# A change to a kernel

A Trainium2 kernel in raw Bass for eight cores. Each change is traced through the code before it is run; then its result is given, and at the end why.

## The inputs

From the reference program:

~~~python
D_MODEL = 2048
BATCH = 2
SEQ = 4096
DEPTH = 1
HEAD_DIM = 128
ATTN_WIDTH = D_MODEL // 2
CONV_WIDTH = D_MODEL - ATTN_WIDTH
N_Q_HEADS = ATTN_WIDTH // HEAD_DIM
N_KV_HEADS = max(1, N_Q_HEADS // 4)
KV_WIDTH = N_KV_HEADS * HEAD_DIM
WINDOW = 128
BLOCK = 128
CONV_K = 3
D_FF = ((8 * D_MODEL // 3 + 255) // 256) * 256
EPS = 1e-6
NEG_INF = -1e30
SPLIT_SIZES = (ATTN_WIDTH, KV_WIDTH, KV_WIDTH, CONV_WIDTH, CONV_WIDTH, CONV_WIDTH)
IN_WIDTH = sum(SPLIT_SIZES)
def setup_inputs(seed: int = 0) -> dict:
    key = jax.random.key(seed)
    ks = jax.random.split(key, 17)
    f32 = jnp.float32
    nrm = lambda k, shape, sc: jax.random.normal(k, shape, f32) * sc
    gain = lambda k, shape: 1.0 + 0.02 * jax.random.normal(k, shape, f32)
    return {
        "x": jax.random.normal(ks[0], (BATCH, SEQ, D_MODEL), f32),
        "attn_norm_w": gain(ks[1], (DEPTH, D_MODEL)),
        "w_in": nrm(ks[2], (DEPTH, D_MODEL, IN_WIDTH), D_MODEL ** -0.5),
        "sink_logits": nrm(ks[3], (DEPTH, N_Q_HEADS), 0.5),
        "mix_conv_w": nrm(ks[4], (DEPTH, CONV_K, CONV_WIDTH), CONV_K ** -0.5),
        "mix_conv_b": nrm(ks[5], (DEPTH, CONV_WIDTH), 0.02),
        "attn_out_norm_w": gain(ks[6], (DEPTH, ATTN_WIDTH)),
        "conv_out_norm_w": gain(ks[7], (DEPTH, CONV_WIDTH)),
        "w_out": nrm(ks[8], (DEPTH, D_MODEL, D_MODEL), D_MODEL ** -0.5),
        "ffn_norm_w": gain(ks[9], (DEPTH, D_MODEL)),
        "w_gate": nrm(ks[10], (DEPTH, D_MODEL, D_FF), D_MODEL ** -0.5),
        "w_up": nrm(ks[11], (DEPTH, D_MODEL, D_FF), D_MODEL ** -0.5),
        "ffn_conv_w": nrm(ks[12], (DEPTH, CONV_K, D_FF), CONV_K ** -0.5),
        "ffn_conv_b": nrm(ks[13], (DEPTH, D_FF), 0.02),
        "w_down": nrm(ks[14], (DEPTH, D_FF, D_MODEL), D_FF ** -0.5),
        "final_norm_w": gain(ks[15], (D_MODEL,)),
    }
~~~

## The kernel

This version passes the check below. Parts that the changes do not touch are left out, as marked.

~~~python
import numpy as np
import concourse.bass as bass
import concourse.mybir as mybir
from concourse.bass_utils import run_bass_kernel_spmd
F32 = mybir.dt.float32
BF16 = mybir.dt.bfloat16
AF = mybir.ActivationFunctionType
ALU = mybir.AluOpType
D = 2048
S = 4096
NB = 2
TOK = 1024
HALO = 129
EXT = TOK + 2 * HALO
NQ = TOK + 2
DFF = 5632
NCH = DFF // 128
GRP = 11
NGRP = NCH // GRP
INW = 4608
EPS = 1e-6
MASK = 1.0e30
NPAR = 282
SMALL = 0
A0 = 2688
XRES = A0
H2T = XRES + 65664
MIXT = H2T + 32832
REST = MIXT + 32832
ARENA = REST + 78476
H1T = A0
QT = H1T + 41024
KT = QT + 16416
VTOK = KT + 5632
SQ = VTOK + 5632
RSTDBC = SQ + 16416
SBUF = RSTDBC + 5120
assert SBUF + 3080 <= RSTDBC + 8208
R1BC = RSTDBC + 8208
assert R1BC + 5136 <= MIXT
KRAW = SQ
VRAW = KRAW + 10256
assert VRAW + 11264 <= R1BC
NXB = 12
WBUF = REST
R2 = REST + 32768
UBUF = R2
CUBUF = UBUF + 4116
YCV = CUBUF + 4116
R1SQ = YCV + 4104
PBUF = R2 + 16452
PN = PBUF + 3080
PT = PN + 2304
BIAS2 = PT + 1536
Q9 = BIAS2 + 1032
BIAST = Q9 + 32
KMASK = BIAST + 6144
SQC = KMASK + 520
assert SQC + 12312 <= ARENA
ACC1 = R2
SQX = ACC1 + 5632
LN1 = SQX
assert SQX + 3 * 2568 <= PBUF
ACT0 = MIXT
WDB = ACT0 + 45056
GBUF = WDB + 22528
ABUF = GBUF + 4108
R2BC = ABUF + 4104
SEG = 342
GUB = REST + 49152
assert R2BC + 4104 <= GUB
SM_IDENT = 0
SM_ONES = 256
SM_PAR = 512
SM_ST = 1640
SM_HF = 2144
SM_EPS = 2152
SM_ONESF = 2160
SEGX = [(0, 640), (640, 642)]
KP = [0, 320, 640, 961]
KN = [320, 320, 321, 321]
VT = [[0, 1, 2, 3, 4], [5, 6, 7, 8, 9, 10]]
W_BLOCKS = [128 * hh for hh in range(8)]
for _g in range(8):
    W_BLOCKS += [3584 + 128 * _g, 2560 + 128 * _g, 1536 + 128 * _g]
NSEG = 3 * len(W_BLOCKS)
NATT = 66
NL = 258
AO = 8
P_AW, P_CW, P_MW0, P_MW1, P_MW2, P_MB, P_SINK, P_FW0 = 0, 8, 16, 24, 32, 40, 48, 56
P_FW1, P_FW2, P_FB = P_FW0 + 44, P_FW0 + 88, P_FW0 + 132
ST_MIN, ST_DEN, ST_RCP, ST_NSINK, ST_R1 = 0, 3, 6, 9, 19
P_W2, P_WF, P_W1, P_SINK2 = P_FB + 44, P_FB + 60, P_FB + 76, P_FB + 92
OUT_BANK = (4, 0)
GATE_BANK = 4
DOWN_BANKS = (2, 3, 7)
PARTS = [(0, 512), (512, 256), (768, 128), (896, 128)]
def _ranges(c0, n):
    out = []
    off = 0
    while n > 0:
        m = min(512, n)
        out.append((c0, m, off))
        c0 += m
        off += m
        n -= m
    return out
def seg_cols(b, k):
    if b < 8 or (b - 8) % 3 == 2:
        return 128 + SEG * k, SEG
    return 127 + (SEG + 1) * k, SEG + 1
def adds_to(p):
    return (p + 1) - 1 - (1 if p >= 16 else 0)
def att(n):
    g, r = n // 33, n % 33
    if r == 32:
        return 4 * g, 9, 8, NL
    return 4 * g + r // 8, r % 8 + 1, 128, 384
def sinks_to(n):
    return sum(1 for q in range(n + 1) if att(q)[1] in (1, 2, 9))
EDGE = {1: (0, 129, 0), 2: (0, 1, 128), 8: (257, 127, 130), 9: (129, 129, 130)}
def edges_to(n):
    return sum(1 for q in range(n + 1) if att(q)[1] in EDGE)
def part_units(p):
    t0, nt = PARTS[p]
    r = 512 // nt
    return [(j * r, r) for j in range(16 // r)]
def slot_count(i):
    return i // 8 + (1 if i % 8 >= 4 else 0)
def gslot(c, k):
    return (2 * c + k + 3) % 6
class Mem:
    def __init__(self, arena, ps):
        self.arena = arena
        self.ps = ps
        cv = self.view
        self.ident = cv(SM_IDENT, [128], BF16)
        self.ones = cv(SM_ONES, [128], BF16)
        self.par = cv(SM_PAR, [NPAR], F32)
        self.st = cv(SM_ST, [126], F32)
        self.hf = cv(SM_HF, [2], F32)
        self.onesf = cv(SM_ONESF, [128], F32)
        self.epsT = cv(SM_EPS, [1], F32)
        self.h1T = cv(H1T, [16, EXT], BF16)
        self.h1flat = cv(H1T, [16 * EXT], BF16)
        self.qT = cv(QT, [8, NQ], BF16)
        self.kT = cv(KT, [2, 1408], BF16)
        self.vtok = cv(VTOK, [11, 256], BF16)
        self.vraw = cv(VRAW, [11, 256], F32)
        self.diag = cv(KRAW, [10, 128], F32)
        self.diag2 = cv(KRAW + 5120, [2], F32)
        self.sq = cv(SQ, [8, NQ], BF16)
        self.rstdbc = cv(RSTDBC, [2, NQ], F32)
        self.r1bc = cv(R1BC, [1284], F32)
        self.kraw = cv(KRAW, [2, EXT], F32)
        self.xb = [cv(MIXT + 2568 * i, [642], F32) for i in range(NXB)]
        self.mixT = cv(MIXT, [16, NQ], BF16)
        self.wob = cv(WBUF, [8, 16, 128], BF16)
        self.wkv = cv(WBUF, [16, 512], BF16)
        self.u_sb = cv(UBUF, [1029], F32)
        self.cu = cv(CUBUF, [1029], F32)
        self.ycv = cv(YCV, [1026], F32)
        self.r1sq = cv(R1SQ, [1029], F32)
        self.bias2 = cv(BIAS2, [2, NL], BF16)
        self.q9 = cv(Q9, [2, 8], BF16)
        self.pf = [cv(PBUF, [385], F32), cv(PBUF + 1540, [385], F32)]
        self.sb = [cv(SBUF, [385], F32), cv(SBUF + 1540, [385], F32)]
        self.pn = [cv(PN + 768 * i, [384], BF16) for i in range(3)]
        self.pt = [cv(PT, [3, 128], BF16), cv(PT + 768, [3, 128], BF16)]
        self.biasT = cv(BIAST, [8, 384], BF16)
        self.kmask = cv(KMASK, [260], BF16)
        self.sqc = cv(SQC, [6, NQ], BF16)
        self.acc1 = cv(ACC1, [1408], F32)
        self.sqx = [cv(SQX + 2568 * i, [642], F32) for i in range(3)]
        self.ln1 = cv(LN1, [1284], F32)
        self.xres = cv(XRES, [16, NQ], F32)
        self.h2T = cv(H2T, [16, NQ], BF16)
        self.sqt = cv(GBUF, [NQ], F32)
        self.acc = cv(ABUF, [NQ], F32)
        self.r2bc = cv(R2BC, [NQ], F32)
        self.actb = [cv(ACT0, [GRP, 1024], BF16), cv(ACT0 + 22528, [GRP, 1024], BF16)]
        self.gub = cv(GUB, [6, 16, 128], BF16)
        self.wdb = [cv(WDB, [GRP, 512], BF16), cv(WDB + 11264, [GRP, 512], BF16), cv(ACT0, [GRP, 512], BF16),
                    cv(ACT0 + 11264, [GRP, 512], BF16)]
        self.gbuf = cv(GBUF, [NQ + 1], F32)
        self.abuf = cv(ABUF, [1024], F32)
        self.sq3 = [cv(GBUF, [512], F32), cv(GBUF + 2048, [512], F32)]
        self.acc3 = [cv(ABUF, [512], F32), cv(ABUF + 2048, [512], F32)]
        self.r3bc = [cv(R2BC, [512], F32), cv(R2BC + 2048, [512], F32)]
        self.yt = [None, cv(H2T, [16, 256], F32), cv(H2T + 16384, [16, 128], F32), cv(H2T + 24576, [16, 128], F32)]
    def view(self, off, shape, dtype):
        n = int(np.prod(shape))
        sz = 2 if dtype == BF16 else 4
        assert off % 4 == 0
        w = (n * sz + 3) // 4
        assert off + 4 * w <= ARENA, (off, shape)
        ap = self.arena[:, off // 4: off // 4 + w]
        if dtype == BF16:
            ap = ap.bitcast(BF16)[:, 0:n]
        if len(shape) == 2:
            ap = ap.rearrange("p (a b) -> p a b", a=shape[0], b=shape[1])
        elif len(shape) == 3:
            ap = ap.rearrange("p (a b c) -> p a b c", a=shape[0], b=shape[1], c=shape[2])
        return ap
    def psb(self, bank):
        return self.ps[:, bank * 512:(bank + 1) * 512].bitcast(BF16).rearrange("p (a b) -> p a b", a=8, b=128)
    def thirds(self, bank, lo, n):
        return self.ps[:, bank * 512:(bank + 3) * 512].rearrange("p (a b) -> p a b", a=3, b=512)[:, :, lo:lo + n]
    def sq_conv(self, g):
        return self.sqc[:, g, :] if g < 6 else self.sq[:, g - 6, :]
    def xpart(self, p, dc, r):
        t0, nt = PARTS[p]
        return self.xres[:, dc:dc + r, 1 + t0:1 + t0 + nt]
class Sems:
    def __init__(self, nc):
# ... lines 216 to 253 left out
        self.rcp = s("rcp")
        self.pn = s("pn")
        self.t_mm = s("t_mm")
        self.ptc = s("ptc")
        self.pv_mm = s("pv_mm")
        self.ave = s("ave")
# ... lines 260 to 286 left out
def build_program():
    nc = bass.Bass("TRN2", target_bir_lowering=False)
    dt = {}
    dt["xA"] = nc.dram_tensor("xA", [16, 128, 640], F32, kind="ExternalInput").ap()
    dt["xB"] = nc.dram_tensor("xB", [16, 128, 642], F32, kind="ExternalInput").ap()
    dt["w_kv"] = nc.dram_tensor("w_kv", [8, 128, 1024], F32, kind="ExternalInput").ap()
    dt["w_in"] = nc.dram_tensor("w_in", [36, 128, 2048], F32, kind="ExternalInput").ap()
    dt["w_out"] = nc.dram_tensor("w_out", [16, 128, 2048], F32, kind="ExternalInput").ap()
    dt["w_gate"] = nc.dram_tensor("w_gate", [NCH, 128, 2048], F32, kind="ExternalInput").ap()
    dt["w_up"] = nc.dram_tensor("w_up", [NCH, 128, 2048], F32, kind="ExternalInput").ap()
    dt["w_down"] = nc.dram_tensor("w_down", [16, 128, GRP * 512], F32, kind="ExternalInput").ap()
    dt["xT"] = nc.dram_tensor("xT", [16, 128, NQ], F32, kind="ExternalInput").ap()
    dt["params"] = nc.dram_tensor("params", [128, NPAR], F32, kind="ExternalInput").ap()
    dt["kmask"] = nc.dram_tensor("kmask", [128, 260], F32, kind="ExternalInput").ap()
    dt["hflag"] = nc.dram_tensor("hflag", [128, 2], F32, kind="ExternalInput").ap()
    dt["biast"] = nc.dram_tensor("biast", [128, 8 * 384], F32, kind="ExternalInput").ap()
    dt["bias2"] = nc.dram_tensor("bias2", [8, 2 * NL], F32, kind="ExternalInput").ap()
    dt["ident"] = nc.dram_tensor("ident", [128, 128], F32, kind="ExternalInput").ap()
    dt["y"] = nc.dram_tensor("y", [128, 16 * TOK], F32, kind="ExternalOutput").ap()
    m = Mem(nc.alloc_sbuf_tensor("arena", [128, ARENA // 4], F32), nc.alloc_psum_tensor("ps", [128, 4096], F32))
# ... lines 307 to 342 left out
    e.wait_ge(s.d_out, 16 * 4 * len(PARTS))
def pool_program(e, dt, m, s):
    def load_win(i):
        sl = i % 8
        if i < 6:
            e.wait_ge(s.sq1, 30 if i == 4 else 32)
        elif i < 12:
            e.wait_ge(s.v_mm, 2)
        else:
            e.wait_ge(s.seg_mm, 3 * (i - 11))
        e.dma_start(out=m.wob[:, sl].rearrange("p a b -> p (a b)"), in_=dt["w_in"][W_BLOCKS[i - 4] // 128]).then_inc(s.d_wb[sl], 16)
    def load_wo(dc):
        sl = (36 + dc) % 8
        if dc < 8:
            e.wait_ge(s.seg_mm, 3 * (25 + dc))
        else:
            e.wait_ge(s.o_mm, dc - 7)
        e.dma_start(out=m.wob[:, sl].rearrange("p a b -> p (a b)"), in_=dt["w_out"][dc]).then_inc(s.d_wb[sl], 16)
    def load_gu(h):
        c, k = h // 2, h % 2
        src = dt["w_gate"] if k == 0 else dt["w_up"]
        if h >= 6:
            e.wait_ge(s.g_mm if k == 0 else s.up_mm, c - 2)
        sl = gslot(c, k)
        e.dma_start(out=m.gub[:, sl].rearrange("p a b -> p (a b)"), in_=src[c]).then_inc(s.d_gu[sl], 16)
    def load_wd(k):
        b = k % 2 if k < 14 else k - 12
        if k >= 14:
            e.wait_ge(s.dn_mm, 8 * 12)
        elif k >= 2:
            e.wait_ge(s.dn_mm, 8 * (k - 1))
        e.dma_start(out=m.wdb[b].rearrange("p a b -> p (a b)"), in_=dt["w_down"][k]).then_inc(s.d_wd[b], 16)
    for q in range(8):
        if q >= 2:
            e.wait_ge(s.sq1, 2 * q - 3)
        e.dma_start(out=m.wkv[:, 2 * q:2 * q + 2, :].rearrange("p a b -> p (a b)"), in_=dt["w_kv"][q]).then_inc(s.d_wk[q], 16)
    e.dma_start(out=m.ident, in_=dt["ident"][:, :]).then_inc(s.d_id, 16)
    e.dma_start(out=m.kmask, in_=dt["kmask"][:, :]).then_inc(s.d_km, 16)
    def probabilities(n):
        hq, i, nq, nk = att(n)
        e.wait_ge(s.rcp, n + 1)
        if n >= 3:
            e.wait_ge(s.t_mm, n - 2)
        e.tensor_scalar_mul(out=m.pn[n % 3][0:nq, 0:nk], in0=m.pf[n % 2][0:nq, 0:nk],
                            scalar1=m.st[0:nq, ST_RCP + n % 3:ST_RCP + n % 3 + 1]).then_inc(s.pn, 1)
    for i in range(4, 12):
        load_win(i)
        if i == 6:
            e.dma_start(out=m.biasT.rearrange("p a b -> p (a b)"), in_=dt["biast"][:, :]).then_inc(s.d_bt, 16)
            e.dma_start(out=m.bias2[0:8].rearrange("p a b -> p (a b)"), in_=dt["bias2"][:, :]).then_inc(s.d_b2, 16)
    for x in range(3, NSEG + 1):
        if x % 3 == 0:
            i = 11 + x // 3
            if i < 36:
                load_win(i)
            else:
                load_wo(i - 36)
        if 0 <= x - AO - 1 < NATT:
            probabilities(x - AO - 1)
    for dc in range(8, 16):
        load_wo(dc)
    for h in range(6):
        load_gu(h)
    e.wait_ge(s.o_mm, 16)
    load_wd(0)
    load_wd(1)
    def after_chunk(c):
        for h in range(2 * (c + 3), min(2 * (c + 4), 2 * NCH)):
            load_gu(h)
    for c in range(GRP):
        after_chunk(c)
    for gi in range(1, NGRP):
        after_chunk(gi * GRP)
        for k in range(4 * gi - 2, 4 * gi + 1):
            load_wd(k)
        for cl in range(1, GRP):
            after_chunk(gi * GRP + cl)
            if cl == 1:
                load_wd(4 * gi + 1)
            if gi == NGRP - 1 and cl in (2, 3):
                load_wd(4 * gi + cl)
    for p in range(len(PARTS)):
        u0 = sum(len(part_units(q)) for q in range(p))
        for j in range(1, len(part_units(p)) - (1 if p == 3 else 0)):
            u = u0 + j
            e.wait_ge(s.sq3s, u + 1)
            if u - p - 1 > 0:
                e.wait_ge(s.acc3s, u - p - 1)
            e.tensor_tensor(out=m.acc3[p % 2], in0=m.acc3[p % 2], in1=m.sq3[u % 2], op=ALU.add).then_inc(s.acc3s, 1)
    e.wait_ge(s.xw, 4)
    e.wait_ge(s.r3, 9)
    nt = PARTS[3][1]
    e.tensor_tensor(out=m.yt[3][:, 12:16, :], in0=m.xpart(3, 12, 4), in1=m.r3bc[1][:, 0:nt].unsqueeze(1).to_broadcast([128, 4, nt]),
                    op=ALU.mult).then_inc(s.yp, 1)
def pe_program(e, m, s):
    ps = m.ps
    def x_piece(p):
        if p % 2 == 0:
            e.wait_ge(s.xcd, p // 2 + 1)
        else:
            e.wait_ge(s.xca, p // 2 + 1)
    def kv_chunk(sg, kc):
        x_piece(16 * sg + kc)
        if sg == 0 and kc % 2 == 0:
            e.wait_ge(s.d_wk[kc // 2], 16)
        for g in range(2):
            if sg == 1 and kc == 0:
                e.wait_ge(s.kraw, g + 1)
            for h in range(2):
# ... lines 452 to 458 left out
        for jj in order if sg == 1 else [q for q in order if q < 5]:
            j = VT[sg][jj]
            if sg == 1 and kc == 0 and jj in (0, 4):
                e.wait_ge(s.vout, 1 if jj == 0 else 2)
            nk = 2 if j == 10 and kc == 15 else 128
            c0 = 4 * 512 + 256 * jj
            ins = e.matmul(ps[0:nk, c0:c0 + 256], lhsT=m.h1flat[:, kc * EXT + 128 * j:kc * EXT + 128 * j + nk],
                           rhs=m.wkv[:, kc, 256:512], start=(kc == 0 and jj % 2 == 0), stop=(kc == 15 and jj % 2 == 0))
        if kc == 15:
            ins.then_inc(s.v_mm, 1)
    def x_sums():
        e.wait_ge(s.acc1, 30)
        e.wait_ge(s.vout, 4)
        for k in range(4):
            ins = e.matmul(ps[:, (4 + k) * 512:(4 + k) * 512 + 321], lhsT=m.onesf, rhs=m.acc1[:, 321 * k:321 * (k + 1)],
                           start=True, stop=True)
        ins.then_inc(s.st1_mm, 1)
    def seg(x):
        b, k = x // 3, x % 3
        c0, n = seg_cols(b, k)
        bk = x % 4
        if k == 0:
            e.wait_ge(s.d_wb[(b + 4) % 8], 16 * slot_count(b + 4))
        if x < 4:
            e.wait_ge(s.kraw, 3 if x < 2 else 4)
        else:
            e.wait_ge(s.seg_ev, x - 3)
        for kc in range(16):
            ins = e.matmul(ps[:, bk * 512:bk * 512 + n], lhsT=m.wob[:, (b + 4) % 8, kc, :], rhs=m.h1T[:, kc, c0:c0 + n],
                           start=(kc == 0), stop=(kc == 15))
        ins.then_inc(s.seg_mm, 1)
    def scores(n):
        hq, i, nq, nk = att(n)
        c0, k0 = 128 * (i - 1), 128 * (i - 1)
        bk = 4 + n % 2
        if n == 0:
            e.wait_ge(s.r1, 1)
            e.wait_ge(s.kn, 2)
            e.wait_ge(s.d_id, 16)
        if i == 1:
            e.wait_ge(s.seg_ev, 3 * (hq + 1))
        if i == 9:
            e.wait_ge(s.q9, hq // 4 + 1)
        if n >= 2:
            e.wait_ge(s.sadd, n - 1)
        q = m.qT[:, hq, c0:c0 + nq] if i < 9 else m.q9[:, hq // 4, :]
        ins = e.matmul(ps[0:nq, bk * 512:bk * 512 + nk], lhsT=q, rhs=m.kT[:, hq // 4, k0:k0 + nk], start=True, stop=True)
        ins.then_inc(s.s_mm, 1)
    def turn(n):
        hq, i, nq, nk = att(n)
        e.wait_ge(s.pn, n + 1)
        if n >= 1:
            e.wait_ge(s.ptc, n)
        for kb in range(3):
            ins = e.transpose(out=m.psb(6)[:, kb, 0:nq], in_=m.pn[n % 3][0:nq, 128 * kb:128 * kb + 128],
                              identity=m.ident[0:nq, 0:nq])
        ins.then_inc(s.t_mm, 1)
    def mix_values(n):
        hq, i, nq, nk = att(n)
        g = hq // 4
        if n == 0:
            e.wait_ge(s.vn, 1)
        e.wait_ge(s.ptc, n + 1)
        if n >= 1:
            e.wait_ge(s.ave, 2 * n)
        for kb in range(3):
            j = i - 1 + kb
            nt = 128 if j < 10 else 2
            ins = e.matmul(ps[:, 7 * 512:7 * 512 + nq], lhsT=m.vtok[0:nt, j, 128 * g:128 * g + 128], rhs=m.pt[n % 2][0:nt, kb, 0:nq],
                           start=(kb == 0), stop=(kb == 2))
        ins.then_inc(s.pv_mm, 1)
    def column_sums(half, k, bk):
        for c in range(8):
            ins = e.matmul(ps[:, bk * 512:bk * 512 + SEG], lhsT=m.ones, rhs=(m.sq[:, c, :] if half == 0 else m.sq_conv(c))[:, k * SEG:(k + 1) * SEG],
                           start=(c == 0), stop=(c == 7))
        ins.then_inc(s.st_mm, 1)
    def out_mm(dc, kc, k):
        bk = OUT_BANK[dc % 2] + k
        return e.matmul(ps[:, bk * 512:bk * 512 + SEG], lhsT=m.wob[:, (36 + dc) % 8, kc, :],
                        rhs=m.mixT[:, kc, k * SEG:(k + 1) * SEG], start=(kc == 0), stop=(kc == 15))
    e.wait_ge(s.consts, 1)
    for sg in range(2):
        for kc in range(16):
            kv_chunk(sg, kc)
    for x in range(NSEG):
        if 0 <= x - AO < NATT:
            scores(x - AO)
        if 0 <= x - AO - 3 < NATT:
            turn(x - AO - 3)
        if 0 <= x - AO - 4 < NATT:
            mix_values(x - AO - 4)
        if x == NATT + AO + 5:
            e.wait_ge(s.ave, 2 * NATT)
            for k in range(3):
                column_sums(0, k, 4 + k)
        if x == 1:
            x_sums()
        seg(x)
    e.wait_ge(s.mixn, 8)
    e.wait_ge(s.d_wb[4], 16 * slot_count(36))
    for k in range(3):
        for kc in range(8):
            out_mm(0, kc, k)
    for k, bk in enumerate((7, 3, 2)):
        e.wait_ge(s.bo, 2 * (21 + k) + 1)
        e.wait_ge(s.seg_ev, NSEG)
        column_sums(1, k, bk)
    e.wait_ge(s.d_wb[5], 16 * slot_count(37))
    for k in range(3):
        if k == 2:
            e.wait_ge(s.st_ln, 7)
        for kc in range(8):
            out_mm(1, kc, k)
    for kc in range(8, 16):
        e.wait_ge(s.mixn, kc + 1)
        for dc in range(2):
            for k in range(3):
                ins = out_mm(dc, kc, k)
            if kc == 15:
                ins.then_inc(s.o_mm, 1)
    for dc in range(2, 16):
        e.wait_ge(s.d_wb[(36 + dc) % 8], 16 * slot_count(36 + dc))
        e.wait_ge(s.o_add, dc - 1)
        for kc in range(16):
            for k in range(3):
                ins = out_mm(dc, kc, k)
        ins.then_inc(s.o_mm, 1)
    def gate(c):
        sl = gslot(c, 0)
        e.wait_ge(s.d_gu[sl], 16 * (c // 3 + 1))
        if c == 0:
            e.wait_ge(s.o_add, 15)
        else:
# ... lines 592 to 599 left out
    def column_sums2():
        e.wait_ge(s.acc2, 15)
        for k in range(3):
            bk = DOWN_BANKS[k]
            ins = e.matmul(ps[:, bk * 512:bk * 512 + SEG], lhsT=m.onesf, rhs=m.acc[:, k * SEG:(k + 1) * SEG],
                           start=True, stop=True)
        ins.then_inc(s.st2_mm, 1)
    def up(c):
        sl = gslot(c, 1)
        e.wait_ge(s.d_gu[sl], 16 * ((2 * c + 1) // 6 + 1))
        if c >= 1:
            e.wait_ge(s.f2, 6 * c)
        rg = _ranges(0, 1024)
        for kc in range(16):
            for (cc, w, off) in rg:
                ins = e.matmul(ps[:, off:off + w], lhsT=m.gub[:, sl, kc, :], rhs=m.h2T[:, kc, cc:cc + w],
                               start=(kc == 0), stop=(kc == 15))
        ins.then_inc(s.up_mm, 1)
# ... lines 618 to 636 left out
    def part_sums(p):
# ... lines 638 to 642 left out
        for q in range(r):
            ins = e.matmul(ps[:, p * 512:p * 512 + nt], lhsT=m.onesf, rhs=m.acc3[p % 2][:, q * nt:(q + 1) * nt],
                           start=(q == 0), stop=(q == r - 1 and not last))
        if last:
            e.wait_ge(s.sq3s, units)
# ... lines 648 to 651 left out
    def last_down():
# ... lines 653 to 655 left out
        for p in range(len(PARTS)):
            t0, nt = PARTS[p]
            for j, (dc0, r) in enumerate(part_units(p)):
# ... lines 659 to 661 left out
                for q in range(r):
                    dc = dc0 + q
                    b = dc // 4
                    f0 = 128 * (dc % 4)
                    if p == 0 and dc % 4 == 0:
                        e.wait_ge(s.d_wd[b], 16 * 7 if b < 2 else 16)
                    for kc in range(GRP):
                        if u == 0 and kc == GRP - 1:
                            e.wait_ge(s.f2, 6 * NCH)
                        ins = e.matmul(ps[:, bk * 512 + q * nt:bk * 512 + (q + 1) * nt], lhsT=m.wdb[b][:, kc, f0:f0 + 128],
                                       rhs=m.actb[ab][:, kc, t0:t0 + nt], start=(kc == 0), stop=(kc == GRP - 1))
                ins.then_inc(s.dn_mm, 1)
                u += 1
                if j == 1 and p >= 1:
                    part_sums(p - 1)
        part_sums(len(PARTS) - 1)
# ... lines 678 to 691 left out
def act_program(e, m, s):
    ps, st, par = m.ps, m.st, m.par
    def x_piece(p):
        sg, kc = p // 16, p % 16
        c0, n = SEGX[sg]
        xb = m.xb[p % NXB][:, 0:n]
        e.wait_ge(s.d_xb[p % NXB], 16 * (p // NXB + 1))
        if kc > 0 and p >= 3 and adds_to(p - 3) > 0:
            e.wait_ge(s.acc1, adds_to(p - 3))
        e.activation(out=m.acc1[:, c0:c0 + n] if kc == 0 else m.sqx[p % 3][:, 0:n], in_=xb, func=AF.Square).then_inc(s.sq1, 1)
        if p % 2 == 1:
            e.activation(out=m.h1T[:, kc, c0:c0 + n], in_=xb, func=AF.Copy, scale=par[:, P_W1 + kc:P_W1 + kc + 1]).then_inc(s.xca, 1)
    def k_out(sg):
        e.wait_ge(s.k_mm, sg + 1)
        n = KN[2 * sg]
        c0 = KP[2 * sg]
        for g in range(2):
            src = ps[:, 2 * g * 512:(2 * g + 2) * 512].rearrange("p (a b) -> p a b", a=2, b=512)[:, :, 0:n]
            e.activation(out=m.kraw[:, g, c0:c0 + 2 * n].rearrange("p (a b) -> p a b", a=2, b=n), in_=src, func=AF.Copy).then_inc(s.kraw, 1)
    def x_scales():
        e.wait_ge(s.st1_mm, 1)
        src = ps[:, 4 * 512:8 * 512].rearrange("p (a b) -> p a b", a=4, b=512)[:, :, 0:321]
        e.activation(out=m.ln1.rearrange("p (a b) -> p a b", a=4, b=321), in_=src, func=AF.Ln, scale=1.0 / D, bias=m.epsT).then_inc(s.r1, 1)
        e.wait_ge(s.r1, 1)
        e.activation(out=m.r1bc, in_=m.ln1, func=AF.Exp, scale=-0.5).then_inc(s.r1, 1)
        e.activation(out=m.r1sq, in_=m.ln1[:, 127:1156], func=AF.Exp, scale=-1.0).then_inc(s.r1, 1)
    def v_scaled():
        e.wait_ge(s.diag, 4)
        for j in range(11):
            nk = 128 if j < 10 else 2
            ins = e.activation(out=m.vtok[0:nk, j, :], in_=m.vraw[0:nk, j, :], func=AF.Copy, scale=st[0:nk, ST_R1 + j:ST_R1 + j + 1])
        ins.then_inc(s.vn, 1)
    def exp_scores(n):
        hq, i, nq, nk = att(n)
        e.wait_ge(s.smin, n + 1)
        if n >= 2:
            e.wait_ge(s.pn, n - 1)
        e.activation(out=m.pf[n % 2][0:nq, 0:nk + 1], in_=m.sb[n % 2][0:nq, 0:nk + 1], func=AF.Exp, scale=-1.0,
                     bias=st[0:nq, ST_MIN + n % 3:ST_MIN + n % 3 + 1],
                     accum_out=st[0:nq, ST_DEN + n % 3:ST_DEN + n % 3 + 1]).then_inc(s.s_exp, 1)
    def turned_out(n):
        hq, i, nq, nk = att(n)
        e.wait_ge(s.t_mm, n + 1)
        if n >= 2:
            e.wait_ge(s.pv_mm, n - 1)
        e.activation(out=m.pt[n % 2][:, :, 0:nq], in_=m.psb(6)[:, 0:3, 0:nq], func=AF.Copy).then_inc(s.ptc, 1)
    def values_out(n):
        hq, i, nq, nk = att(n)
        c0 = 128 * (i - 1)
        e.wait_ge(s.pv_mm, n + 1)
        if i == 9:
            for h in range(4):
                ins = e.activation(out=m.mixT[:, hq + h, 1024:1026], in_=ps[:, 7 * 512 + 2 * h:7 * 512 + 2 * h + 2], func=AF.Copy,
                                   scale=par[:, P_AW + hq + h:P_AW + hq + h + 1])
            ins.then_inc(s.ave, 1)
            e.activation(out=m.sq[:, hq:hq + 4, 1024:1026], in_=ps[:, 7 * 512:7 * 512 + 8].rearrange("p (a b) -> p a b", a=4, b=2),
                         func=AF.Square).then_inc(s.ave, 1)
            return
        e.activation(out=m.mixT[:, hq, c0:c0 + nq], in_=ps[:, 7 * 512:7 * 512 + nq], func=AF.Copy,
                     scale=par[:, P_AW + hq:P_AW + hq + 1]).then_inc(s.ave, 1)
        e.activation(out=m.sq[:, hq, c0:c0 + nq], in_=ps[:, 7 * 512:7 * 512 + nq], func=AF.Square).then_inc(s.ave, 1)
    def middle_tap(g):
        e.wait_ge(s.seg_ev, 3 * (8 + 3 * g) + 6)
        if g >= 1:
            e.wait_ge(s.bo, 6 * g)
        e.activation(out=m.ycv, in_=m.cu[:, 1:1027], func=AF.Identity, scale=par[:, P_MW1 + g:P_MW1 + g + 1],
                     bias=par[:, P_MB + g:P_MB + g + 1]).then_inc(s.tap1, 1)
    def conv_out(g, k):
        c0 = SEG * k
        e.wait_ge(s.seg_ev, 3 * (8 + 3 * g) + 7 + k)
        e.activation(out=m.sq_conv(g)[:, c0:c0 + SEG], in_=m.ycv[:, c0:c0 + SEG], func=AF.Square).then_inc(s.bo, 1)
        e.activation(out=m.mixT[:, 8 + g, c0:c0 + SEG], in_=m.ycv[:, c0:c0 + SEG], func=AF.Copy,
                     scale=par[:, P_CW + g:P_CW + g + 1]).then_inc(s.bo, 1)
    e.wait_ge(s.consts, 1)
    e.wait_ge(s.d_par, 16)
    for p in range(17):
        x_piece(p)
    k_out(0)
    for p in range(17, 32):
        x_piece(p)
    k_out(1)
    x_scales()
    for x in range(NSEG + 1):
        if x == AO - 2:
            v_scaled()
        if 0 <= x - AO - 3 < NATT:
            turned_out(x - AO - 3)
        if 0 <= x - AO - 4 < NATT:
            values_out(x - AO - 4)
        if 0 <= x - AO < NATT:
            exp_scores(x - AO)
        if x == NATT + AO + 6:
            e.wait_ge(s.st_mm, 3)
            e.activation(out=m.rstdbc[:, 0, :].rearrange("p (a b) -> p a b", a=3, b=SEG), in_=m.thirds(4, 0, SEG), func=AF.Ln,
                         scale=1.0 / 1024, bias=m.epsT).then_inc(s.st_ln, 1)
            e.wait_ge(s.st_ln, 1)
            e.activation(out=m.rstdbc[:, 0, :], in_=m.rstdbc[:, 0, :], func=AF.Exp, scale=-0.5).then_inc(s.st_ln, 1)
        if x > 24 and (x - 24) % 9 == 0:
            conv_out((x - 24) // 9 - 1, 0)
            conv_out((x - 24) // 9 - 1, 1)
        if x > 25 and (x - 24) % 9 == 1 or x == NSEG:
            conv_out((x - 24) // 9 - 1, 2)
        if x >= 24 and (x - 24) % 9 == 6:
            middle_tap((x - 24) // 9)
    for k, bk in enumerate((7, 3, 2)):
        e.wait_ge(s.st_mm, 3 + k + 1)
        e.activation(out=m.rstdbc[:, 1, SEG * k:SEG * (k + 1)], in_=ps[:, bk * 512:bk * 512 + SEG], func=AF.Ln,
                     scale=1.0 / 1024, bias=m.epsT).then_inc(s.st_ln, 1)
        e.wait_ge(s.st_ln, 3 + 2 * k)
        e.activation(out=m.rstdbc[:, 1, SEG * k:SEG * (k + 1)], in_=m.rstdbc[:, 1, SEG * k:SEG * (k + 1)], func=AF.Exp,
                     scale=-0.5).then_inc(s.st_ln, 1)
    for dc in range(16):
        e.wait_ge(s.o_add, dc + 1)
        if dc >= 2:
            e.wait_ge(s.acc2, dc - 1)
        e.activation(out=m.acc if dc == 0 else m.sqt, in_=m.xres[:, dc, :], func=AF.Square).then_inc(s.sq2, 1)
        if dc == 0:
            e.wait_ge(s.mixn, 16)
        w2 = par[:, P_W2 + dc:P_W2 + dc + 1]
        e.activation(out=m.h2T[:, dc, 0:1025], in_=m.xres[:, dc, 1:1026], func=AF.Copy, scale=w2)
        e.activation(out=m.h2T[:, dc, 1025:1026], in_=m.xres[:, dc, 0:1], func=AF.Copy, scale=w2).then_inc(s.h2c, 1)
    e.wait_ge(s.st2_mm, 1)
    e.activation(out=m.sqt[:, 0:2 * SEG].rearrange("p (a b) -> p a b", a=2, b=SEG),
                 in_=ps[:, 2 * 512:4 * 512].rearrange("p (a b) -> p a b", a=2, b=512)[:, :, 0:SEG], func=AF.Ln, scale=1.0 / D,
                 bias=m.epsT).then_inc(s.r2, 1)
    e.activation(out=m.sqt[:, 2 * SEG:NQ], in_=ps[:, 7 * 512:7 * 512 + SEG], func=AF.Ln, scale=1.0 / D,
                 bias=m.epsT).then_inc(s.r2, 1)
    e.wait_ge(s.r2, 2)
    e.activation(out=m.r2bc[:, 0:1025], in_=m.sqt[:, 1:1026], func=AF.Exp, scale=-0.5).then_inc(s.r2, 1)
    e.activation(out=m.r2bc[:, 1025:1026], in_=m.sqt[:, 0:1], func=AF.Exp, scale=-0.5).then_inc(s.r2, 1)
    for c in range(NCH):
        e.wait_ge(s.f2, 6 * c + 2)
        e.activation(out=m.abuf, in_=m.gbuf[:, 1:1025], func=AF.Identity, scale=par[:, P_FW1 + c:P_FW1 + c + 1],
                     bias=par[:, P_FB + c:P_FB + c + 1]).then_inc(s.f1, 1)
        e.wait_ge(s.f2, 6 * c + 4)
        e.activation(out=m.abuf, in_=m.abuf, func=AF.Silu).then_inc(s.f1, 1)
    def part_scales(p):
        t0, nt = PARTS[p]
        rr = m.r3bc[p % 2][:, 0:nt]
        r3 = ps[:, p * 512:p * 512 + nt]
        e.wait_ge(s.st3_mm, p + 1)
        e.activation(out=rr, in_=r3, func=AF.Ln, scale=1.0 / D, bias=m.epsT).then_inc(s.r3, 1)
        e.wait_ge(s.r3, 2 * p + 1)
        e.activation(out=r3, in_=rr, func=AF.Exp, scale=-0.5).then_inc(s.r3, 1)
        if p == 3:
            e.wait_ge(s.r3, 8)
            e.activation(out=rr, in_=rr, func=AF.Exp, scale=-0.5).then_inc(s.r3, 1)
    u = 0
    for p in range(len(PARTS)):
        t0, nt = PARTS[p]
        for j, (dc0, r) in enumerate(part_units(p)):
            e.wait_ge(s.dn_add, 96 + u + 1)
            if j == 0 and p >= 2:
                e.wait_ge(s.st3_mm, p - 1)
            used = u - p - (1 if j == 1 else 2)
            if j >= 1 and used > 0:
                e.wait_ge(s.acc3s, used)
            dst = m.acc3[p % 2] if j == 0 else m.sq3[u % 2]
            e.activation(out=dst.rearrange("p (a b) -> p a b", a=r, b=nt), in_=m.xpart(p, dc0, r), func=AF.Square).then_inc(s.sq3s, 1)
            if p == 3:
                e.wait_ge(s.sq3s, u + 1)
                for dc in range(dc0, dc0 + r):
                    x = m.xres[:, dc, 1 + t0:1 + t0 + nt]
                    ins = e.activation(out=x, in_=x, func=AF.Copy, scale=par[:, P_WF + dc:P_WF + dc + 1])
                ins.then_inc(s.xw, 1)
            u += 1
            if j == 1 and p >= 1:
                part_scales(p - 1)
    part_scales(len(PARTS) - 1)
def dve_program(e, m, s):
    ps, st, par = m.ps, m.st, m.par
    def x_piece(p):
        sg, kc = p // 16, p % 16
        c0, n = SEGX[sg]
        if p % 2 == 0:
            e.wait_ge(s.d_xb[p % NXB], 16 * (p // NXB + 1))
            e.tensor_scalar_mul(out=m.h1T[:, kc, c0:c0 + n], in0=m.xb[p % NXB][:, 0:n],
                                scalar1=par[:, P_W1 + kc:P_W1 + kc + 1]).then_inc(s.xcd, 1)
        if kc >= 1:
            e.wait_ge(s.sq1, p + 1)
            if adds_to(p) >= 2:
                e.wait_ge(s.acc1, adds_to(p) - 1)
            e.tensor_tensor(out=m.acc1[:, c0:c0 + n], in0=m.acc1[:, c0:c0 + n], in1=m.sqx[p % 3][:, 0:n], op=ALU.add).then_inc(s.acc1, 1)
    def v_out(sg):
        e.wait_ge(s.v_mm, sg + 1)
        j0, nj = VT[sg][0], len(VT[sg])
        e.tensor_copy(out=m.vraw[:, j0:j0 + 4, :].rearrange("p a b -> p (a b)"), in_=ps[:, 4 * 512:6 * 512]).then_inc(s.vout, 1)
        e.tensor_copy(out=m.vraw[:, j0 + 4:j0 + nj, :].rearrange("p a b -> p (a b)"),
                      in_=ps[:, 6 * 512:6 * 512 + 256 * (nj - 4)]).then_inc(s.vout, 1)
    def seg_out(x):
        b, k = x // 3, x % 3
        c0, n = seg_cols(b, k)
        src = ps[:, (x % 4) * 512:(x % 4) * 512 + n]
        e.wait_ge(s.seg_mm, x + 1)
        if b < 8:
            if x == 0:
                e.wait_ge(s.r1, 2)
            e.scalar_tensor_tensor(out=m.qT[:, b, SEG * k:SEG * (k + 1)], in0=src, scalar=-float(128 ** -0.5),
                                   in1=m.r1bc[:, c0:c0 + n], op0=ALU.mult, op1=ALU.mult).then_inc(s.seg_ev, 1)
            return
        kind = (b - 8) % 3
        o = n * k
        if kind == 0:
            if b == 8:
                e.wait_ge(s.r1, 3)
            e.tensor_tensor(out=m.u_sb[:, o:o + n], in0=src, in1=m.r1sq[:, o:o + n], op=ALU.mult).then_inc(s.seg_ev, 1)
        elif kind == 1:
            if k == 0:
                e.wait_ge(s.seg_ev, x)
            e.tensor_tensor(out=m.cu[:, o:o + n], in0=src, in1=m.u_sb[:, o:o + n], op=ALU.mult).then_inc(s.seg_ev, 1)
        else:
            if k == 0:
                e.wait_ge(s.tap, 3 * ((b - 8) // 3 + 1))
            e.tensor_tensor(out=m.ycv[:, o:o + n], in0=src, in1=m.ycv[:, o:o + n], op=ALU.mult).then_inc(s.seg_ev, 1)
    def score_min(n):
        hq, i, nq, nk = att(n)
        c0 = (4 + n % 2) * 512
        sb = m.sb[n % 2]
        if n == 0:
            e.wait_ge(s.d_bt, 16)
            e.wait_ge(s.d_b2, 16)
            e.wait_ge(s.d_km, 16)
            e.wait_ge(s.nsink, 1)
        e.wait_ge(s.s_mm, n + 1)
        if n >= 2:
            e.wait_ge(s.s_exp, n - 1)
        ns = ST_NSINK + (hq if i < 9 else 8 + hq // 4)
        if i <= 2 or i == 9:
            e.tensor_copy(out=sb[0:nq, nk:nk + 1], in_=st[0:nq, ns:ns + 1]).then_inc(s.sinkc, 1)
        bias = m.biasT[0:nq, hq, :] if i < 9 else m.bias2[0:8, hq // 4, :]
        e.tensor_tensor(out=sb[0:nq, 0:nk], in0=ps[0:nq, c0:c0 + nk], in1=bias, op=ALU.add).then_inc(s.sadd, 1)
        if i <= 2 or i == 9:
            e.wait_ge(s.sinkc, sinks_to(n))
        e.wait_ge(s.sadd, n + 1)
        if i in EDGE:
            o, w, k = EDGE[i]
            e.tensor_tensor(out=sb[0:nq, o:o + w], in0=sb[0:nq, o:o + w], in1=m.kmask[0:nq, k:k + w], op=ALU.add).then_inc(s.sedge, 1)
            e.wait_ge(s.sedge, edges_to(n))
        e.tensor_scalar(out=sb[0:nq, 0:nk + 1], in0=sb[0:nq, 0:nk + 1], scalar1=1.0, scalar2=None, op0=ALU.mult, op1=ALU.min,
                        accum_out=st[0:nq, ST_MIN + n % 3:ST_MIN + n % 3 + 1]).then_inc(s.smin, 1)
    def reciprocal(n):
        hq, i, nq, nk = att(n)
        e.wait_ge(s.s_exp, n + 1)
        if n >= 3:
            e.wait_ge(s.pn, n - 2)
        e.reciprocal(out=st[0:nq, ST_RCP + n % 3:ST_RCP + n % 3 + 1], in_=st[0:nq, ST_DEN + n % 3:ST_DEN + n % 3 + 1]).then_inc(s.rcp, 1)
    def token_scales():
        r = st[:, ST_R1:ST_R1 + 10]
        e.wait_ge(s.d_id, 16)
        e.wait_ge(s.kn, 2)
        e.tensor_tensor(out=m.diag, in0=m.r1bc[:, 0:1280].rearrange("p (a b) -> p a b", a=10, b=128),
                        in1=m.ident.unsqueeze(1).to_broadcast([128, 10, 128]), op=ALU.mult).then_inc(s.diag, 1)
        e.tensor_tensor(out=m.diag2[0:2, :], in0=m.r1bc[0:2, 1280:1282], in1=m.ident[0:2, 0:2], op=ALU.mult).then_inc(s.diag, 1)
        e.wait_ge(s.diag, 2)
        e.tensor_reduce(out=r, in_=m.diag, axis=mybir.AxisListType.X, op=ALU.add).then_inc(s.diag, 1)
        e.tensor_reduce(out=st[0:2, ST_R1 + 10:ST_R1 + 11], in_=m.diag2[0:2, :], axis=mybir.AxisListType.X, op=ALU.add).then_inc(s.diag, 1)
    def first_tap(g):
        e.wait_ge(s.tap1, g + 1)
        e.scalar_tensor_tensor(out=m.ycv, in0=m.cu[:, 0:1026], scalar=par[:, P_MW0 + g:P_MW0 + g + 1], in1=m.ycv,
                               op0=ALU.mult, op1=ALU.add).then_inc(s.tap, 1)
    def last_tap(g):
        e.wait_ge(s.tap, 3 * g + 1)
        e.scalar_tensor_tensor(out=m.ycv, in0=m.cu[:, 2:1028], scalar=par[:, P_MW2 + g:P_MW2 + g + 1], in1=m.ycv,
                               op0=ALU.mult, op1=ALU.add).then_inc(s.tap, 1)
    def row_scale(g):
        e.wait_ge(s.tap, 3 * g + 2)
        e.tensor_tensor(out=m.ycv, in0=m.ycv, in1=m.r1bc[:, 128:128 + NQ], op=ALU.mult).then_inc(s.tap, 1)
    def norm_mix(half, c):
        cc = half * 8 + c
        e.tensor_tensor(out=m.mixT[:, cc, :], in0=m.mixT[:, cc, :], in1=m.rstdbc[:, half, :], op=ALU.mult).then_inc(s.mixn, 1)
    e.memset(m.ones, 1.0)
    e.memset(m.onesf, 1.0)
    e.memset(m.acc1[:, EXT:1408], 0.0)
    e.memset(m.kT[:, :, EXT:1408], 0.0)
    e.memset(m.epsT, EPS).then_inc(s.consts, 1)
    e.wait_ge(s.d_par, 16)
    e.tensor_scalar_mul(out=st[:, ST_NSINK:ST_NSINK + 8], in0=par[:, P_SINK:P_SINK + 8], scalar1=-1.0)
    e.tensor_scalar_mul(out=st[:, ST_NSINK + 8:ST_NSINK + 10], in0=par[:, P_SINK2:P_SINK2 + 2], scalar1=-1.0).then_inc(s.nsink, 1)
    for p in range(17):
        x_piece(p)
    v_out(0)
    for p in range(17, 32):
        x_piece(p)
    v_out(1)
    for x in range(NSEG + 1):
        ph = (x - 24) % 9
        conv = x >= 24
        if x >= 1 and not (conv and ph >= 7):
            seg_out(x - 1)
        if x == 4:
            for g in range(2):
                e.tensor_tensor(out=m.kT[:, g, 0:EXT], in0=m.kraw[:, g, :], in1=m.r1bc[:, 0:EXT], op=ALU.mult).then_inc(s.kn, 1)
        if x in (12, 24):
            g = x // 12 - 1
            e.wait_ge(s.seg_ev, x)
            e.tensor_copy(out=m.q9[:, g, :].rearrange("p (a b) -> p a b", a=4, b=2), in_=m.qT[:, 4 * g:4 * g + 4, 1024:1026]).then_inc(s.q9, 1)
        if x == 5:
            token_scales()
        if 0 <= x - AO < NATT:
            score_min(x - AO)
        if 0 <= x - AO - 1 < NATT:
            reciprocal(x - AO - 1)
        if conv and x < NSEG and ph == 6:
            first_tap((x - 24) // 9)
        if conv and ph == 7:
            last_tap((x - 24) // 9)
        if conv and ph == 8:
            row_scale((x - 24) // 9)
            seg_out(x - 2)
            seg_out(x - 1)
        c = x - (NATT + AO + 7)
        if 0 <= c < 8:
            if c == 0:
                e.wait_ge(s.st_ln, 2)
                e.wait_ge(s.ave, 2 * NATT)
            norm_mix(0, c)
    e.wait_ge(s.st_ln, 8)
    e.wait_ge(s.bo, 2 * 24)
    for c in range(8):
        norm_mix(1, c)
    for dc in range(16):
        e.wait_ge(s.d_xr[dc], 16)
        e.wait_ge(s.o_mm, dc + 1)
        x3 = m.xres[:, dc, :].rearrange("p (a b) -> p a b", a=3, b=SEG)
        e.tensor_tensor(out=x3, in0=m.thirds(OUT_BANK[dc % 2], 0, SEG), in1=x3, op=ALU.add).then_inc(s.o_add, 1)
        if dc >= 1:
            e.wait_ge(s.sq2, dc + 1)
            if dc >= 2:
                e.wait_ge(s.acc2, dc - 1)
            e.tensor_tensor(out=m.acc, in0=m.acc, in1=m.sqt, op=ALU.add).then_inc(s.acc2, 1)
    e.wait_ge(s.d_hf, 16)
    e.wait_ge(s.r2, 4)
    e.tensor_tensor(out=m.r2bc[:, 1024:1026], in0=m.r2bc[:, 1024:1026], in1=m.hf, op=ALU.mult).then_inc(s.r2m, 1)
    e.wait_ge(s.r2m, 1)
    def chunk(c):
        a, g = m.abuf, m.gbuf
        ab, cl = (c // GRP) % 2, c % GRP
        e.wait_ge(s.g_mm, c + 1)
        left = (GATE_BANK + 2) * 512 + SEG - 1
        e.tensor_tensor(out=g[:, 0:1], in0=ps[:, left:left + 1], in1=m.r2bc[:, 1025:1026], op=ALU.mult).then_inc(s.f2, 1)
        e.tensor_tensor(out=g[:, 1:1027].rearrange("p (a b) -> p a b", a=3, b=SEG), in0=m.thirds(GATE_BANK, 0, SEG),
                        in1=m.r2bc.rearrange("p (a b) -> p a b", a=3, b=SEG), op=ALU.mult).then_inc(s.f2, 1)
        e.wait_ge(s.f1, 2 * c + 1)
        e.scalar_tensor_tensor(out=a, in0=g[:, 0:1024], scalar=par[:, P_FW0 + c:P_FW0 + c + 1], in1=a,
                               op0=ALU.mult, op1=ALU.add).then_inc(s.f2, 1)
        e.wait_ge(s.f2, 6 * c + 3)
        e.scalar_tensor_tensor(out=a, in0=g[:, 2:1026], scalar=par[:, P_FW2 + c:P_FW2 + c + 1], in1=a,
                               op0=ALU.mult, op1=ALU.add).then_inc(s.f2, 1)
        e.wait_ge(s.f1, 2 * c + 2)
        e.tensor_tensor(out=a, in0=a, in1=m.r2bc[:, 0:1024], op=ALU.mult).then_inc(s.f2, 1)
        e.wait_ge(s.f2, 6 * c + 5)
        e.wait_ge(s.up_mm, c + 1)
        if c >= 2 * GRP and cl == 0:
            e.wait_ge(s.dn_mm, 32 * (c // GRP - 1))
        e.tensor_tensor(out=m.actb[ab][:, cl, :], in0=ps[:, 0:1024], in1=a, op=ALU.mult).then_inc(s.f2, 1)
    def add_down(gi):
        for dc in range(16):
            for half in range(2):
                u = (gi * 16 + dc) * 2 + half
                bk = DOWN_BANKS[u % 3]
                xr = m.xres[:, dc, 1 + 512 * half:513 + 512 * half]
                e.wait_ge(s.dn_mm, u + 1)
                e.tensor_tensor(out=xr, in0=ps[:, bk * 512:(bk + 1) * 512], in1=xr, op=ALU.add).then_inc(s.dn_add, 1)
    def final_scale(p, dc):
        t0, nt = PARTS[p]
        x = m.xres[:, dc, 1 + t0:1 + t0 + nt]
        e.scalar_tensor_tensor(out=x if p == 0 else m.yt[p][:, dc, :], in0=ps[:, p * 512:p * 512 + nt],
                               scalar=par[:, P_WF + dc:P_WF + dc + 1], in1=x, op0=ALU.mult, op1=ALU.mult).then_inc(s.yo, 1)
    def final_quarter(q):
        nt = PARTS[3][1]
        e.wait_ge(s.xw, q + 1)
        e.tensor_tensor(out=m.yt[3][:, 4 * q:4 * q + 4, :], in0=ps[:, 3 * 512:3 * 512 + nt].unsqueeze(1).to_broadcast([128, 4, nt]),
                        in1=m.xpart(3, 4 * q, 4), op=ALU.mult).then_inc(s.yo, 1)
    def add_last():
        u = 0
        for p in range(len(PARTS)):
# ... lines 1068 to 1070 left out
            for j, (dc0, r) in enumerate(units):
# ... lines 1072 to 1076 left out
                u += 1
                if p >= 1 and j >= 2:
                    if j == 2:
                        e.wait_ge(s.r3, 2 * p)
# ... lines 1081 to 1095 left out
_CACHE = {}
def _host_tables():
    slopes = 2.0 ** (-(np.arange(1, 9)))
    rel = np.arange(384)[None, :] - 128 - np.arange(128)[:, None]
    T = np.empty((128, 8, 384), np.float32)
    for h in range(8):
        T[:, h, :] = np.where(np.abs(rel) <= 128, slopes[h] * np.abs(rel), MASK)
    T2 = np.stack([T[0:2, 4 * g:4 * g + 4, 0:NL].transpose(1, 0, 2).reshape(8, NL) for g in range(2)], axis=1)
    return T.reshape(128, 8 * 384), np.ascontiguousarray(T2).reshape(8, 2 * NL)
# ... lines 1105 to 1125 left out
    def blocks(w, kc, n):
        g = w.reshape(w.shape[0] // (128 * kc), kc, 128, w.shape[1] // n, n)
        return np.ascontiguousarray(g.transpose(0, 3, 2, 1, 4)).reshape(-1, 128, kc * n)
# ... lines 1129 to 1139 left out
    for core in range(8):
# ... lines 1141 to 1163 left out
    for core in range(8):
# ... lines 1165 to 1171 left out
~~~

## The check

Each version is built for the chip and then run in the instruction-level simulator with its race detector on. The run must end, and the outputs must be finite and agree with the reference within bounds. A version can fail by a data race, a semaphore race, a deadlock, NaN or inf, wrong values, a read of memory that it has not written, or a refusal by the build. The simulator fills memory that was never written with NaN and refuses most reads of bytes that still belong to an earlier tile.

## Change 1, to the kernel above

~~~diff
--- before.py
+++ after.py
@@ -50,7 +50,7 @@
 R1SQ = YCV + 4104
 PBUF = R2 + 16452
 PN = PBUF + 3080
-PT = PN + 2304
+PT = PN + 3072
 BIAS2 = PT + 1536
 Q9 = BIAS2 + 1032
 BIAST = Q9 + 32
@@ -165,7 +165,7 @@
         self.q9 = cv(Q9, [2, 8], BF16)
         self.pf = [cv(PBUF, [385], F32), cv(PBUF + 1540, [385], F32)]
         self.sb = [cv(SBUF, [385], F32), cv(SBUF + 1540, [385], F32)]
-        self.pn = [cv(PN + 768 * i, [384], BF16) for i in range(3)]
+        self.pn = [cv(PN + 768 * i, [384], BF16) for i in range(4)]
         self.pt = [cv(PT, [3, 128], BF16), cv(PT + 768, [3, 128], BF16)]
         self.biasT = cv(BIAST, [8, 384], BF16)
         self.kmask = cv(KMASK, [260], BF16)
@@ -381,9 +381,9 @@
     def probabilities(n):
         hq, i, nq, nk = att(n)
         e.wait_ge(s.rcp, n + 1)
-        if n >= 3:
-            e.wait_ge(s.t_mm, n - 2)
-        e.tensor_scalar_mul(out=m.pn[n % 3][0:nq, 0:nk], in0=m.pf[n % 2][0:nq, 0:nk],
+        if n >= 4:
+            e.wait_ge(s.t_mm, n - 3)
+        e.tensor_scalar_mul(out=m.pn[n % 4][0:nq, 0:nk], in0=m.pf[n % 2][0:nq, 0:nk],
                             scalar1=m.st[0:nq, ST_RCP + n % 3:ST_RCP + n % 3 + 1]).then_inc(s.pn, 1)
     for i in range(4, 12):
         load_win(i)
@@ -397,8 +397,8 @@
                 load_win(i)
             else:
                 load_wo(i - 36)
-        if 0 <= x - AO - 1 < NATT:
-            probabilities(x - AO - 1)
+        if 0 <= x - AO - 2 < NATT:
+            probabilities(x - AO - 2)
     for dc in range(8, 16):
         load_wo(dc)
     for h in range(6):
@@ -510,7 +510,7 @@
         if n >= 1:
             e.wait_ge(s.ptc, n)
         for kb in range(3):
-            ins = e.transpose(out=m.psb(6)[:, kb, 0:nq], in_=m.pn[n % 3][0:nq, 128 * kb:128 * kb + 128],
+            ins = e.transpose(out=m.psb(6)[:, kb, 0:nq], in_=m.pn[n % 4][0:nq, 128 * kb:128 * kb + 128],
                               identity=m.ident[0:nq, 0:nq])
         ins.then_inc(s.t_mm, 1)
     def mix_values(n):
@@ -543,11 +543,11 @@
     for x in range(NSEG):
         if 0 <= x - AO < NATT:
             scores(x - AO)
-        if 0 <= x - AO - 3 < NATT:
-            turn(x - AO - 3)
         if 0 <= x - AO - 4 < NATT:
-            mix_values(x - AO - 4)
-        if x == NATT + AO + 5:
+            turn(x - AO - 4)
+        if 0 <= x - AO - 5 < NATT:
+            mix_values(x - AO - 5)
+        if x == NATT + AO + 6:
             e.wait_ge(s.ave, 2 * NATT)
             for k in range(3):
                 column_sums(0, k, 4 + k)
@@ -774,13 +774,15 @@
     for x in range(NSEG + 1):
         if x == AO - 2:
             v_scaled()
-        if 0 <= x - AO - 3 < NATT:
-            turned_out(x - AO - 3)
         if 0 <= x - AO - 4 < NATT:
-            values_out(x - AO - 4)
-        if 0 <= x - AO < NATT:
-            exp_scores(x - AO)
-        if x == NATT + AO + 6:
+            turned_out(x - AO - 4)
+        if 0 <= x - AO - 5 < NATT:
+            values_out(x - AO - 5)
+        if x >= 24 and (x - 24) % 9 == 6:
+            middle_tap((x - 24) // 9)
+        if 0 <= x - AO - 1 < NATT:
+            exp_scores(x - AO - 1)
+        if x == NATT + AO + 7:
             e.wait_ge(s.st_mm, 3)
             e.activation(out=m.rstdbc[:, 0, :].rearrange("p (a b) -> p a b", a=3, b=SEG), in_=m.thirds(4, 0, SEG), func=AF.Ln,
                          scale=1.0 / 1024, bias=m.epsT).then_inc(s.st_ln, 1)
@@ -791,8 +793,6 @@
             conv_out((x - 24) // 9 - 1, 1)
         if x > 25 and (x - 24) % 9 == 1 or x == NSEG:
             conv_out((x - 24) // 9 - 1, 2)
-        if x >= 24 and (x - 24) % 9 == 6:
-            middle_tap((x - 24) // 9)
     for k, bk in enumerate((7, 3, 2)):
         e.wait_ge(s.st_mm, 3 + k + 1)
         e.activation(out=m.rstdbc[:, 1, SEG * k:SEG * (k + 1)], in_=ps[:, bk * 512:bk * 512 + SEG], func=AF.Ln,
@@ -987,10 +987,10 @@
             e.tensor_copy(out=m.q9[:, g, :].rearrange("p (a b) -> p a b", a=4, b=2), in_=m.qT[:, 4 * g:4 * g + 4, 1024:1026]).then_inc(s.q9, 1)
         if x == 5:
             token_scales()
+        if 0 <= x - AO - 2 < NATT:
+            reciprocal(x - AO - 2)
         if 0 <= x - AO < NATT:
             score_min(x - AO)
-        if 0 <= x - AO - 1 < NATT:
-            reciprocal(x - AO - 1)
         if conv and x < NSEG and ph == 6:
             first_tap((x - 24) // 9)
         if conv and ph == 7:
@@ -999,7 +999,7 @@
             row_scale((x - 24) // 9)
             seg_out(x - 2)
             seg_out(x - 1)
-        c = x - (NATT + AO + 7)
+        c = x - (NATT + AO + 8)
         if 0 <= c < 8:
             if c == 0:
                 e.wait_ge(s.st_ln, 2)
~~~

### Trace

1. The diff, in order.
 - `PT = PN + 3072`: moves pt, bias2, q9, biasT, kmask and sqc up by 768 bytes.
 - `self.pn`: three slots become four.
 - `probabilities`: slot `n % 4`, wait `t_mm >= n - 3` from n = 4, issued at x = n + 10 instead of n + 9.
 - PE: `turn` reads slot `n % 4`; turn moves to x = n + 12, mix_values to n + 13, the first column sums to x = 80.
 - ACT: turned_out at n + 12, values_out at n + 13, `middle_tap` moved ahead of exp_scores, exp_scores at n + 9, first Ln at x = 81.
 - DVE: reciprocal at n + 10 and ahead of score_min; norm_mix(0, c) from x = 82.

2. Space, relative to REST. PBUF is 32768 + 16452 = 49220, PN 52300, PT 55372, BIAS2 56908, Q9 57940, BIAST 57972, KMASK 64116, SQC 64636. The end is 64636 + 12312 = 76948, and ARENA is REST + 78476, so the assert holds and the arena does not grow. Four pn slots need 3072 bytes, exactly PT - PN. All offsets are multiples of 4, as `view` asserts.

3. Do the moved buffers meet another tenant? wkv and wob end at REST + 32768; GBUF, ABUF and R2BC end at REST + 47068. Only gub, REST + 49152 to 73728, shares bytes. Its loads follow `load_wo(15)`, which waits `o_mm >= 8`. The first o_mm increment comes after `e.wait_ge(s.mixn, kc + 1)` with 16, and after column_sums(1) on the PE. Those close every reader of pn, pt, biasT, kmask and sqc.

4. pn slots. The writer is `probabilities(n)`, the reader `turn(n)`. For n = 4, slot 0 was read by turn(0); the wait is `t_mm >= 1`, which turn(0) supplies. For n = 65, slot 1, the wait is 62, supplied by turn(61). The read side waits `pn >= n + 1`. Both sides use modulus 4.

5. Does a turn read unwritten columns? It reads 384 columns, but blocks with i = 9 write only 258 on 8 rows. n = 32 uses slot 0, filled over 128 rows and 384 columns by n = 28 (hq 3, i = 5). n = 65 uses slot 1, filled by n = 61. The tail is finite old data, and mix_values takes `nt = 2` rows at j = 10, so columns past 257 never enter the product. The first four blocks, n = 0 to 3, write all 384 columns. Defined throughout.

6. pf still has two slots while exp moved. exp_scores(n) waits `pn >= n - 1`, so probabilities(n - 2), the last reader of that slot, is complete. probabilities(n) waits `rcp >= n + 1`, which follows `s_exp >= n + 1`. Depth of issue does not weaken either wait.

7. The three-slot statistics stay modulo 3. Can a later stage overwrite an unread one?
 - ST_MIN: score_min(n) overwrites n - 3's value; its wait `s_exp >= n - 1` covers exp(n - 2) and hence exp(n - 3).
 - ST_DEN: exp(n) overwrites n - 3's sum. Its wait `pn >= n - 1` means probabilities(n - 2) ran, which needed reciprocal(n - 2), after reciprocal(n - 3).
 - ST_RCP: reciprocal(n) waits `pn >= n - 2`, so probabilities(n - 3) has read the slot.
 For n = 3 these are s_exp 2, pn 2 and pn 1, each enough. Three slots suffice because the semaphores, not the step numbers, hold them.

8. sb has two slots. score_min(n) waits s_exp n - 1, so exp(n - 2) has read. At DVE step x the moved reciprocal(x - 10) waits s_exp x - 9, and score_min(x - 8) waits the same x - 9. The reorder adds no stronger wait. The kept sink column is still set at i = 1 and 2 on both parities and is not touched by the diff.

9. Deadlock, steady state at step y.
 - DVE y, reciprocal(y - 10), needs exp(y - 10), ACT step y - 1.
 - ACT y, exp(y - 9), needs score_min(y - 9), DVE step y - 1, and probabilities(y - 11), Pool step y - 1.
 - Pool y, probabilities(y - 10), needs reciprocal(y - 10) at DVE y and turn(y - 14), PE y - 2; its loads wait seg_mm y, from PE y - 1.
 - PE y, turn(y - 12), needs Pool y - 2 and turned_out(y - 13), ACT y - 1; mix(y - 13) needs turned_out(y - 13), ACT y - 1, and values_out(y - 14), ACT y - 1.
 - ACT y, turned_out(y - 12) and values_out(y - 13), need PE y, before seg(y) there.
 - PE scores(y - 8) needs sadd from score_min(y - 10), DVE y - 2.
 - DVE y score_min(y - 8) needs PE y scores, which are the first work of that step.
 Every edge goes to an earlier step or to an earlier place in the same step, with no loop.

10. Does moved `middle_tap` close a loop? At y = 30 + 9g it waits seg_ev 30 + 9g, supplied by seg_out(y - 1) at the start of DVE step y, and bo 6g, from conv_out(g - 1, 0..2) at ACT steps 24 + 9g and 25 + 9g. DVE first_tap at y waits tap1 after its score_min, while exp(y - 9) behind middle_tap needs only DVE y - 1. For g = 0, y = 30; for g = 7, y = 93; both hold.

11. Delayed seg_out: at phase 7 it is skipped and done at phase 8, so seg_out(m) runs by DVE step m + 2. PE seg(x) waits seg_ev x - 3, from seg_out(x - 4), by DVE step x - 2, whose own needs are ACT x - 3 or x - 2 and PE x - 2. Clear of the cycle. ycv reuse at middle_tap is held by bo, and cu reuse by first_tap's wait on tap1 and by last_tap's and row_scale's waits on tap.

12. Tail of the loop. probabilities(65) is at x = 75, turn at 77, mix at 78, values_out(65) at ACT 78. column_sums(0) at PE 80 waits ave 132, so banks 4, 5 and 6 have been drained (sadd and ptc precede ave in the chain). ACT waits st_mm 3 at x = 81. norm_mix(0, 0..7) runs at 82 to 89, within the 97 trips. `mixn` still reaches 8 before out_mm(0).

13. Does the later column sum clash with sq reuse? sq_conv(6) and sq_conv(7) write sq rows 0 and 1. conv_out(6, 0) comes at ACT x = 87, after the ACT wait `st_mm >= 3` at 81. Ordered. rstdbc half 0 spans 4104 bytes and sb starts at 5120, so the Ln does not meet sb; half 1 is written after the loop.

14. First trips: scores(0) at 8, exp at ACT 9, reciprocal and probabilities at 10, turn at 12, mix at 13. v_scaled stays at ACT 6 and mix waits `vn`. sq, which overlays kraw and vraw, is first written behind pv_mm, behind vn.

15. New operands: the Pool multiply keeps SBUF input and output, consistent with the Trainium skill's PSUM page, which denies GpSimd any PSUM access. Bank 6 has its one writer turn, with `ptc >= n`, and bank 7 has `ave >= 2n`; the same page's requirement that engines never share a bank at once is met. sp_program is left out, so its waits are not judged; totals of the printed semaphores are unchanged.

16. Forecast: no fault was found. The riskiest access is the reuse of two-slot pf and three-slot ST_DEN under the delayed exp, closed by `e.wait_ge(s.pn, n - 1)`. The version is expected to pass.

Verdict before the run: it passes the check (chance of passing: 95 in 100).

### Result

The version passed the check. It also gave the right result on a Trainium2 chip.

## Why change 1 passed

A near version failed with a data race:

~~~text
PsumBankConflict: PSUM bank conflict (core 0): Activation READ(ps) and the earlier PE WRITE(ps) both use PSUM bank 6, partitions 0-31, and nothing orders them: the earlier instruction is PE instruction #528 and engine Activation is only synchronized with PE instructions through #508.
Prior Instruction I-1361 :  PE Matmult out=[dt.bfloat16@ps_set+6912:[[8192, 128], [1, 128]]] in=[dt.bfloat16@arena_set:[[106246, 128], [1, 128]], dt.bfloat16@arena_set+93798:[[106246, 128], [1, 128]]] start_tensor_calc=True stop_tensor_calc=True is_transpose=True tile_size=(128, 128) tile_position=(0, 0)  update:S[t_mm]++1
[cut]
~~~

From that version to this one:

~~~diff
--- before.py
+++ after.py
@@ -398,6 +398,6 @@
             else:
                 load_wo(i - 36)
-        if 0 <= x - AO - 1 < NATT:
-            probabilities(x - AO - 1)
+        if 0 <= x - AO - 2 < NATT:
+            probabilities(x - AO - 2)
     for dc in range(8, 16):
         load_wo(dc)
@@ -508,8 +508,8 @@
         hq, i, nq, nk = att(n)
         e.wait_ge(s.pn, n + 1)
-        if n >= 2:
-            e.wait_ge(s.ptc, n - 1)
+        if n >= 1:
+            e.wait_ge(s.ptc, n)
         for kb in range(3):
-            ins = e.transpose(out=m.psb(6)[:, 4 * (n % 2) + kb, 0:nq], in_=m.pn[n % 4][0:nq, 128 * kb:128 * kb + 128],
+            ins = e.transpose(out=m.psb(6)[:, kb, 0:nq], in_=m.pn[n % 4][0:nq, 128 * kb:128 * kb + 128],
                               identity=m.ident[0:nq, 0:nq])
         ins.then_inc(s.t_mm, 1)
@@ -735,5 +735,5 @@
         if n >= 2:
             e.wait_ge(s.pv_mm, n - 1)
-        e.activation(out=m.pt[n % 2][:, :, 0:nq], in_=m.psb(6)[:, 4 * (n % 2):4 * (n % 2) + 3, 0:nq], func=AF.Copy).then_inc(s.ptc, 1)
+        e.activation(out=m.pt[n % 2][:, :, 0:nq], in_=m.psb(6)[:, 0:3, 0:nq], func=AF.Copy).then_inc(s.ptc, 1)
     def values_out(n):
         hq, i, nq, nk = att(n)
@@ -775,12 +775,12 @@
         if x == AO - 2:
             v_scaled()
-        if x >= 24 and (x - 24) % 9 == 6:
-            middle_tap((x - 24) // 9)
         if 0 <= x - AO - 4 < NATT:
             turned_out(x - AO - 4)
         if 0 <= x - AO - 5 < NATT:
             values_out(x - AO - 5)
-        if 0 <= x - AO < NATT:
-            exp_scores(x - AO)
+        if x >= 24 and (x - 24) % 9 == 6:
+            middle_tap((x - 24) // 9)
+        if 0 <= x - AO - 1 < NATT:
+            exp_scores(x - AO - 1)
         if x == NATT + AO + 7:
             e.wait_ge(s.st_mm, 3)
@@ -988,8 +988,8 @@
         if x == 5:
             token_scales()
+        if 0 <= x - AO - 2 < NATT:
+            reciprocal(x - AO - 2)
         if 0 <= x - AO < NATT:
             score_min(x - AO)
-        if 0 <= x - AO - 1 < NATT:
-            reciprocal(x - AO - 1)
         if conv and x < NSEG and ph == 6:
             first_tap((x - 24) // 9)
~~~

The place that could most easily break is PSUM bank 6, where PE transposes block n and ScalarE copies block n-1 out. This version keeps `if n >= 1: e.wait_ge(s.ptc, n)`, so `turn(n)` starts only after `turned_out(n - 1)` has finished. `turned_out(n)` waits `t_mm >= n + 1`. The two engines alternate on the bank.

The near version waited only `ptc >= n - 1` and wrote `4 * (n % 2) + kb`, treating the halves of bank 6 as two buffers. `turn(n)` could then write one half while `turned_out(n - 1)` read the other. The message names this bank, an Activation READ and a PE transpose with nothing ordering them. Its output offset 6912 is 768 past the bank's start at 6144 in bf16 elements, hence block 6 = 4 + 2: the last transpose of an odd n. By the printed waits the reader is `turned_out` of the even block before it: the near version's `ptc >= n - 1` puts `turned_out(n - 2)` before `turn(n)`, and `turned_out(n)` waits for that transpose.

The deciding rule stands in the message and on the Trainium skill's PSUM page: two engines may not use one bank and quadrant at once, even at disjoint columns. The later exp, reciprocal and probabilities stay held by count, as `e.wait_ge(s.pn, n - 1)` in `exp_scores` shows. No chip run of the near version is shown.

The trace in hindsight. Step 15 decided it, closing bank 6 with `ptc >= n`; steps 6, 7 and 9 close slot reuse and the wait cycle. One statement in step 15 is false: "Bank 6 has its one writer turn". The first value matmuls, `x_sums` (k = 2), `column_sums(0, 2, 6)` and the even `out_mm` chunks (4 + 2) also write bank 6. During attention blocks `turn` alone writes it; step 12's `ave >= 132` orders the first column sums after it. Step 3 is also loose: only wob ends at REST + 32768, and wkv (16 * 512 bf16 elements) ends at REST + 16384, which leaves its conclusion unchanged. Step 16 ranks pf and ST_DEN as riskiest, while the near version broke at bank 6. Recounted, step 2's end of 76948 and step 12's 80, 81 and 82 hold. The pass on simulator and chip leaves no printed doubt; step 15 leaves sp_program unjudged.

To carry over. When a change pipelines a PSUM producer and its reader on another engine more deeply, check that the two buffers lie in different banks or quadrants; two column halves of one bank in the same quadrant still need the wait that makes the engines alternate.
